# A change to a kernel

A Trainium2 kernel in raw Bass. Each change is traced through the code before it is run; then its result is given, and at the end why.

## The inputs

From the reference program:

~~~python
D_MODEL = 1024
BATCH = 1
SEQ = 256
DEPTH = 2
N_MIXERS = 4
PLE_DIM = 256
EPS = 1e-6
DSA_PATTERNS = ((128, 1), (512, 4), (2048, 16))
DSA_GROUPS = len(DSA_PATTERNS)
DSA_HEADS = 8
DSA_HEAD_DIM = D_MODEL // DSA_HEADS
DSA_IN = DSA_GROUPS * 3 * DSA_HEADS * DSA_HEAD_DIM
MLA_HEADS = D_MODEL // 64
MLA_Q_LORA = D_MODEL // 4
MLA_KV_LORA = D_MODEL // 8
MLA_NOPE = 64
MLA_ROPE = 32
MLA_V = 64
MLA_IN = MLA_Q_LORA + MLA_KV_LORA + MLA_ROPE
MLA_THETA = 10000.0
Q_BLOCK = 128
RET_HEADS = D_MODEL // 256
RET_QK = 256
RET_V = 512
RET_IN = RET_HEADS * (2 * RET_QK + 2 * RET_V)
RET_CHUNK = 128
RET_THETA = 10000.0
SSD_D_INNER = 2 * D_MODEL
SSD_HEAD_DIM = 64
SSD_HEADS = SSD_D_INNER // SSD_HEAD_DIM
SSD_GROUPS = 4
SSD_HEADS_PER_GROUP = SSD_HEADS // SSD_GROUPS
SSD_STATE = 128
SSD_CONV = 4
SSD_CONV_DIM = SSD_D_INNER + 2 * SSD_GROUPS * SSD_STATE
SSD_IN = SSD_D_INNER + SSD_CONV_DIM + SSD_HEADS
SSD_CHUNK = 128
MOE_GROUPS = 4
MOE_EXPERTS_PER_GROUP = 8
~~~

The reference program's inputs, by name, type and shape:

~~~text
x: float32 [1, 256, 1024]
p: float32 [2, 1, 256, 256]
norm_mix: float32 [2, 1024]
norm_moe: float32 [2, 1024]
norm_ple: float32 [2, 1024]
norm_final: float32 [1024]
dsa_w_in: float32 [1024, 9216]
dsa_w_out: float32 [1024, 1024]
mla_w_in: float32 [1024, 416]
mla_q_norm: float32 [256]
mla_w_qb: float32 [256, 1536]
mla_kv_norm: float32 [128]
mla_w_kvb: float32 [128, 2048]
mla_w_out: float32 [1024, 1024]
ret_w_in: float32 [1024, 6144]
ret_gn_w: float32 [2048]
ret_w_out: float32 [2048, 1024]
ssd_w_in: float32 [1024, 5152]
ssd_conv_w: float32 [4, 3072]
ssd_conv_b: float32 [3072]
ssd_dt_bias: float32 [32]
ssd_A_log: float32 [32]
ssd_D: float32 [32]
ssd_norm_w: float32 [2048]
ssd_w_out: float32 [2048, 1024]
moe_w_group: float32 [2, 1024, 4]
moe_b_group: float32 [2, 4]
moe_w_expert: float32 [2, 1024, 32]
moe_b_expert: float32 [2, 32]
moe_w_gate: float32 [2, 32, 1024, 512]
moe_w_up: float32 [2, 32, 1024, 512]
moe_w_down: float32 [2, 32, 512, 1024]
ple_w: float32 [2, 256, 1024]
ple_w_gate: float32 [2, 1024, 1024]
~~~

## The kernel

This version passes the check below. Parts that the changes do not touch are left out, as marked.

~~~python
from contextlib import ExitStack
import numpy as np
import concourse.bass as bass
from concourse import mybir
F32 = mybir.dt.float32
F32R = mybir.dt.float32r
I32 = mybir.dt.int32
U32 = mybir.dt.uint32
ALU = mybir.AluOpType
ACT = mybir.ActivationFunctionType
AX = mybir.AxisListType
P = 128
T = 256
TC = T // P
# ... lines 15 to 32 left out
NG, EPG, NE, FF = 4, 8, 32, 512
NR = NG + NE
CW = 32
CAP = 32
GE = P // CW
NGRP = NE // GE
NSLOT = (NGRP + 1) * P
BODY = 8
ITERS = NE // BODY
# ... lines 42 to 62 left out
class Tiles:
    DSA_OUT = 0
    MOE = [DSA_OUT + 2, 0]
    PLE = [MOE[0] + 3 * NE - len(ASIDE), 0]
# ... lines 67 to 69 left out
    PLE[1] = MOE[1] + 3 * NE - len(ASIDE)
# ... lines 71 to 97 left out
    def used(t):
# ... lines 99 to 105 left out
        if t < Tiles.PLE[l]:
            n = Tiles.number(l, t)
            return ("gate_ready", "up_ready", "down_ready")[n % 3], NE * l + n // 3 + 1
# ... lines 109 to 112 left out
C_EID = C_SLOT + NGRP
C_GID = C_EID + NE
C_COS = C_GID + NE
# ... lines 116 to 118 left out
SCALED = {0: 0, 1: 1, 4: 2}
# ... lines 120 to 124 left out
def shape_constants():
# ... lines 126 to 135 left out
    c[:, C_SLOT:C_SLOT + NGRP] = 1 + p[:, None] + P * np.arange(NGRP)[None, :]
    c[:, C_EID:C_EID + NE] = np.arange(NE)
    c[:, C_GID:C_GID + NE] = np.arange(NE) // EPG
# ... lines 139 to 161 left out
        self.base, self.before, self.per = it * per, self.n, per
# ... lines 163 to 165 left out
def build(nc, x, out, consts, distances, gains, routers, rows, p_t, dsa_w_in, dsa_w_out, mla_w_in, mla_w_qb,
          mla_w_kvb, mla_w_out, moe_w_gate, moe_w_up, moe_w_down, ple_w, ple_w_gate):
    ctx = ExitStack()
    with ctx:
# ... lines 170 to 172 left out
        def S(name):
            if name not in sems:
                sems[name] = ctx.enter_context(nc.semaphore(name))
            return sems[name]
# ... lines 177 to 182 left out
        x_sb = sb("x_sb", [P, TC, D])
        hs, hs_at = sb_at("hs", [P, TC, KD, P])
# ... lines 185 to 243 left out
        hs_flat = hs[:, :, :, :].rearrange("p c k t -> p (c k t)")
# ... lines 245 to 265 left out
        r_em = scratch(8264, TC, NE)
        r_m0 = scratch(8328, TC, NE)
        r_m1 = scratch(8392, TC, NE)
        r_m = scratch(8456, TC, NE)
        r_wo = scratch(8520, TC, NE)
# ... lines 271 to 316 left out
        def bank(b, *dims):
            v = ps[:, b, :]
            return v if not dims else part(v, 0, *dims)
# ... lines 320 to 327 left out
        def by_chunk(v, c):
            return v.rearrange("p k (r c i) -> p k r c i", c=TC, i=PER)[:, :, :, c, :]
        def in_order(v):
            return v.rearrange("p (r i) -> p i r", r=CLASSES)
        def dsa_fills(h, par, dmas):
            return 16 * dmas if isinstance(h, int) and h < 2 else 16 * dmas // 2 * (h - par) + 16 * dmas
        @block.sync
        def _(sp):
            def wait_free(t, more=0):
                if Tiles.free(t) is not None:
                    sem, value = Tiles.free(t)
                    sp.wait_ge(S(sem), value + more)
            def load(t, src, k, n):
                wait_free(t)
                sp.dma_start(tile(t, k, n), src).then_inc(landed[Tiles.slot(t)], 16)
            def load_head(par, h, before=None):
                for g in range(GROUPS):
                    if before is not None:
                        sp.wait_ge(S("qk_ready"), GROUPS * before + g + 1)
                    for w in range(2):
                        alone = before is None and (par, g, w) == (0, 0, 0)
                        sp.dma_start(w_qk[par][g][:, :, w * DH:(w + 1) * DH],
                                     dsa_in_v[g][:, :, w, bass.ds(DH * h, DH)]
                                     ).then_inc(S("first_q_in") if alone else landed_dsa[DTILES * par + g], 16)
                if before is not None:
                    sp.wait_ge(S("v_ready"), TC * before + TC)
                for g in range(GROUPS):
                    sp.dma_start(w_v[par][:, :, g * DH:(g + 1) * DH],
                                 dsa_in_v[g][:, :, 2, bass.ds(DH * h, DH)]
                                 ).then_inc(landed_dsa[DTILES * par + GROUPS], 16)
            for c in range(TC):
                sp.dma_start(x_sb[:, c, :], x[0, c * P:(c + 1) * P, :]).then_inc(S(f"x_in_{c}"), 16)
                if c == 0:
                    sp.dma_start(cst[:, C_ID:C_LOW], consts[:, C_ID:C_LOW]).then_inc(S("ident_in"), 16)
            for h in range(2):
                load_head(h, h)
            for n in range(2):
                load(Tiles.DSA_OUT + n, dsa_out_v[n], KD, 512)
            with sp.Fori(0, HEADS // 2 - 1) as it:
                for par in range(2):
                    load_head(par, 2 * it + 2 + par, before=2 * it + par)
            def expert_weights(l, e, j):
                one = (moe_w_gate, moe_w_up, moe_w_down)[j][l, bass.ds(e, 1), :, :]
                if j == 2:
                    return one.rearrange("e (p j) n -> p (e j) n", p=P)
                return one.rearrange("e (p k) n -> p (e k) n", k=KD)
            def load_expert_tile(l, n, it=0):
                t, j = Tiles.expert(l, n), n % 3
                wait_free(t, BODY * it)
                k, width = (FF // P, D) if j == 2 else (KD, FF)
                sp.dma_start(tile(t, k, width), expert_weights(l, n // 3 + BODY * it, j)
                             ).then_inc(landed[Tiles.slot(t)], 16)
            def load_aside(l, a, piece, rows):
                e = ASIDE[a] // 3
                sp.dma_start(aside[a][piece], moe_w_down[l, e:e + 1, :, :].rearrange("e (p j) n -> p (e j) n", p=P)[:, rows, :]
                             ).then_inc(S(f"aside_{a}_in"), 16)
            def load_experts(l):
                ring_first = [n for n in range(SETTLED) if n not in ASIDE]
                early, late = ring_first[:4 if l == 0 else 6], ring_first[4 if l == 0 else 6:RING]
                for n in early:
                    load_expert_tile(l, n)
                if l == 0:
                    sp.wait_ge(S("o_ready"), HEADS)
                else:
                    sp.wait_ge(S("m_o_ready"), MH // 2)
                load_aside(l, 0, 0, slice(0, 2))
                load_aside(l, 1, 0, slice(0, 2))
                if l == 0:
                    load_aside(l, 0, 1, slice(2, 3))
                else:
                    load_aside(l, 1, 2, slice(3, 4))
                load_expert_tile(l, late[0])
                sp.wait_ge(S("mix_out"), 4 * (l + 1))
                if l == 1:
                    load_aside(l, 0, 1, slice(2, 3))
                load_aside(l, 0, 2, slice(3, 4))
                load_expert_tile(l, late[1])
                load_aside(l, 1, 1, slice(2, 3))
                if l == 0:
                    load_aside(l, 1, 2, slice(3, 4))
                for n in late[2:]:
                    load_expert_tile(l, n)
                sp.wait_ge(S("scattered"), (NGRP + 1) * l + 1)
                sp.dma_start(x_sb[:, :, :], ple_w[l].rearrange("(k p) n -> p k n", p=P)).then_inc(S("p_in"), 16)
                for n in ring_first[RING:]:
                    load_expert_tile(l, n)
                with sp.Fori(0, ITERS - 1) as it:
                    for n in range(SETTLED, SETTLED + 3 * BODY):
                        load_expert_tile(l, n, it)
                for n in range(LOOPED, 3 * NE):
                    load_expert_tile(l, n)
            def load_ple(l):
                for n in range(2):
                    load(Tiles.PLE[l] + n, ple_gate_v[l][n], KD, 512)
            def load_overflow(l):
                sp.wait_ge(S("flag_ready"), l + 1)
                count = sp.value_load(flag[0:1, l:l + 1], min_val=0, max_val=T)
                with sp.If(count > CAP):
                    sp.wait_ge(S("scattered"), (NGRP + 1) * (l + 1))
                    sp.sem_inc(S(f"o_down{l}"), 1)
                    with sp.Fori(0, NE) as e:
                        for j in range(3):
                            if j == 0:
                                sp.wait_ge(S(f"o_down{l}"), e + 1)
                            else:
                                sp.wait_ge(S(f"o_gate{l}" if j == 1 else f"o_up{l}"), TC * e + TC)
                            wide = (moe_w_gate, moe_w_up)[j % 2][l, bass.ds(e, 1), :, :]
                            sp.dma_start(e_wide_d if j == 2 else e_wide, expert_weights(l, e, j) if j == 2 else
                                         wide.rearrange("e (k p) n -> p (e k) n", p=P)
                                         ).then_inc(S(f"o_landed{l}"), 16)
            load_experts(0)
            load_overflow(0)
            load_ple(0)
            load(Tiles.MLA, mla_w_in.rearrange("(k p) n -> p k n", p=P), KD, MLA_IN)
            load(Tiles.MLA + 1, mla_w_qb.rearrange("(k p) n -> p k n", p=P), QL // P, MH * QK)
            load(Tiles.MLA + 2, mla_w_kvb.rearrange("(k p) n -> p k n", p=P), 1, MH * (NOPE + MV))
            for n in range(2):
                load(Tiles.MLA_OUT + n, mla_out_v[n], KD, 512)
            load_experts(1)
            load_overflow(1)
            load_ple(1)
            for c in range(TC):
                for n in range(2):
                    sp.wait_ge(S("final_d" if n else "final_a"), c + 1)
                    sp.dma_start(out[0, c * P:(c + 1) * P, 512 * n:512 * n + 512], x_sb[:, c, 512 * n:512 * n + 512]
                                 ).then_inc(S("stored"), 16)
            sp.wait_ge(S("stored"), 32 * TC)
        @block.gpsimd
        def _(pool):
            pool.dma_start(wts[:, :], gains).then_inc(S("wts_in"), 16)
            pool.memset(gp8, -BIG).then_inc(S("fills"), 1)
            pool.memset(ones, 1.0).then_inc(S("fills"), 1)
            pool.wait_ge(landed_dsa[GROUPS - 1], dsa_fills(0, 0, 2))
            pool.dma_start(cst[:, C_LOW:C_END], consts[:, C_LOW:C_END]).then_inc(S("cst_in"), 16)
            pool.dma_start(a_dist, distances.rearrange("p (c n) -> p c n", c=TC)).then_inc(S("cst_in"), 16)
            pool.dma_start(r_b, rows[0:1, 0:2 * NR].partition_broadcast(P)).then_inc(S("bias_in"), 16)
            for l in range(2):
                if l == 1:
                    pool.wait_ge(S("logits_ready"), TC)
                pool.dma_start(r_w, routers[l].rearrange("p (k n) -> p k n", k=KD)).then_inc(S("router_in"), 16)
                pool.wait_ge(S("router_in"), 16 * (l + 1))
                pool.wait_ge(S("wts_in"), 16)
                pool.tensor_tensor(r_w, r_w, part(wts, W_ROUTER + KD * l, KD).unsqueeze(2).to_broadcast([P, KD, NR]),
                                   ALU.mult).then_inc(S("router_ready"), 1)
                pool.wait_ge(S("mix_out"), 4 * (l + 1))
                pool.iota(e_iota, [[1, NSLOT]], base=1, channel_multiplier=0,
                          allow_small_or_imprecise_dtypes=True).then_inc(S("iota_ready"), 1)
                pool.dma_start(e_pT, p_t[l].rearrange("(k p) t -> p k t", p=P)).then_inc(S("pT_in"), 16)
                if l == 1:
                    pool.wait_ge(S("down_ready"), NE + ASIDE[1] // 3 + 1)
                    pool.dma_start(f_gain, rows[0:1, 2 * NR:2 * NR + D].partition_broadcast(P)
                                   ).then_inc(S("f_gain_in"), 16)
        def proj_bank(par, n):
            return ((GROUPS + TC) * par + n) % 2
        def mix_bank(l, c, n):
            return 6 + n if l == 1 and c == 1 else 2 * c + n
        def wait_x(eng, i, c, n):
            if i == 0:
                eng.wait_ge(S(f"x_in_{c}"), 16)
            else:
                at = 2 * c + n if i in (1, 4) else 2 * n + c
                eng.wait_ge(S("x_added"), 4 * {1: 0, 3: 1, 4: 2, 6: 3}[i] + at + 1)
        @block.scalar
        def _(act):
            def table(func):
                at = next(spare)
# ... lines 494 to 499 left out
            def scale(i, c):
                act.activation(hs[:, c, 4:8, :], x_sb[:, c, :].rearrange("p (t k) -> p k t", k=KD)[:, 4:8, :],
                               ACT.Copy, scale=rstd[:, c:c + 1]).then_inc(S("hs_a"), 1)
# ... lines 503 to 606 left out
            def experts(l):
# ... lines 608 to 615 left out
                with act.Fori(0, ITERS) as it:
                    for i in range(BODY):
                        e = NE * l + BODY * it + i
# ... lines 619 to 621 left out
                        if i % GE == 0:
                            grp = (NGRP + 1) * l + (BODY // GE) * it + i // GE
                            act.wait_ge(S("scattered"), grp + 1)
# ... lines 625 to 632 left out
                count = act.value_load(flag[0:1, l:l + 1], min_val=0, max_val=T)
                with act.If(count > CAP):
                    with act.Fori(0, NE) as e:
# ... lines 636 to 639 left out
                    act.wait_ge(S(f"o_down{l}"), NE + 1)
# ... lines 641 to 645 left out
            def ple(l):
# ... lines 647 to 654 left out
                def take_x(c):
                    act.wait_ge(S("scattered" if c else "scattered_0"), (NGRP + c) * (l + 1))
# ... lines 657 to 768 left out
        def _(dve):
# ... lines 770 to 787 left out
            def scale(i, c):
                dve.tensor_scalar(hs[:, c, 0:4, :], x_sb[:, c, :].rearrange("p (t k) -> p k t", k=KD)[:, 0:4, :],
                                  rstd[:, c:c + 1], None, ALU.mult).then_inc(S("hs_d"), 1)
# ... lines 791 to 910 left out
            def choose(l, c):
# ... lines 912 to 922 left out
                link(dve.max_index(gi8[:, c, :], gm8[:, c, :], gp8[:, c, :]))
                link(dve.tensor_copy(gif[:, c:c + 1], gi8[:, c, 0:1]))
                link(dve.tensor_scalar(r_em[:, c, :], cst[:, C_GID:C_GID + NE], gif[:, c:c + 1], BIG,
                                       ALU.is_equal, ALU.mult))
                link(dve.scalar_tensor_tensor(out=r_em[:, c, :], in0=r_em[:, c, :], scalar=-BIG,
                                              in1=r_lg[:, c, NG:NR], op0=ALU.add, op1=ALU.add))
                link(dve.max(ev8[:, c, :], r_em[:, c, :]))
                link(dve.max_index(ei8[:, c, :], ev8[:, c, :], r_em[:, c, :]))
                link(dve.tensor_copy(ef[:, c, :], ei8[:, c, 0:2]))
                for a, m in enumerate((r_m0, r_m1)):
                    ins = dve.tensor_scalar(m[:, c, :], cst[:, C_EID:C_EID + NE], ef[:, c, a:a + 1], None, ALU.is_equal)
                link(ins)
                dve.tensor_tensor(r_m[:, c, :], r_m0[:, c, :], r_m1[:, c, :], ALU.add).then_inc(S("choice_ready"), 1)
            def one_hot(c, grp):
                slots = e_iota[:, bass.ds(P * grp, P)]
                link(dve.tensor_scalar(e_oneh[:, c, :], slots, slot_of[:, c, 0:1], None, ALU.is_equal))
                return dve.scalar_tensor_tensor(out=e_oneh[:, c, :], in0=slots, scalar=slot_of[:, c, 1:2],
                                                in1=e_oneh[:, c, :], op0=ALU.is_equal, op1=ALU.add)
            def place(l, c):
                dve.wait_ge(S("choice_ready"), TC * l + c + 1)
                dve.wait_ge(S("ranks_ready"), TC * l + c + 1)
                for a, m in enumerate((r_m0, r_m1)):
                    ins = dve.tensor_tensor_reduce(out=r_junk[:, NE * a:NE * a + NE], in0=bank(5)[:, NE * c:NE * c + NE],
                                                   in1=m[:, c, :], scale=1.0, scalar=0.0, op0=ALU.mult,
                                                   op1=ALU.add, accum_out=rr[:, c, a:a + 1])
                link(ins)
                dve.tensor_scalar(fits[:, c, :], rr[:, c, :], float(CAP), None, ALU.is_lt)
                link(dve.scalar_tensor_tensor(out=slot_of[:, c, :], in0=ef[:, c, :], scalar=float(CW), in1=rr[:, c, :],
                                              op0=ALU.mult, op1=ALU.add))
                link(dve.scalar_tensor_tensor(out=slot_of[:, c, :], in0=slot_of[:, c, :], scalar=1.0,
                                              in1=fits[:, c, :], op0=ALU.add, op1=ALU.mult))
                if c == 0:
                    dve.wait_ge(S("iota_ready"), l + 1)
                one_hot(c, 0).then_inc(S("oneh_first"), 1)
            def weigh_choices(l):
                dve.wait_ge(S("dexp_ready"), l + 1)
                dve.wait_ge(S("gsum_ready"), 2 * l + 2)
                link(dve.scalar_tensor_tensor(out=den1, in0=dif, scalar=1.0, in1=gsum, op0=ALU.add, op1=ALU.mult))
                link(dve.reciprocal(w_in[:, :, 0], den1))
                link(dve.tensor_tensor(w_in[:, :, 1], w_in[:, :, 0], dif, ALU.mult))
                link(dve.tensor_tensor(wgt, w_in, fits, ALU.mult))
                link(dve.tensor_tensor(wov, w_in, wgt, ALU.subtract))
            def spilled(l):
                dve.wait_ge(S("counts_ready"), l + 1)
                link(dve.tensor_reduce(cmax[0:1, :], bank(7)[0:1, 0:NE], AX.X, ALU.max))
                dve.tensor_copy(flag[0:1, l:l + 1], cmax[0:1, :]).then_inc(S("flag_ready"), 1)
                for c in range(TC):
                    link(dve.tensor_scalar(r_wo[:, c, :], r_m0[:, c, :], wov[:, c, 0:1], None, ALU.mult))
                    link(dve.scalar_tensor_tensor(out=r_wo[:, c, :], in0=r_m1[:, c, :], scalar=wov[:, c, 1:2],
                                                  in1=r_wo[:, c, :], op0=ALU.mult, op1=ALU.add))
            def overflow_rows(l):
                for c in range(TC):
                    ins = dve.tensor_scalar(r_wo[:, c, :], r_wo[:, c, :], rstd[:, c:c + 1], None, ALU.mult)
                ins.then_inc(S(f"o_x{l}"), 1)
                dve.wait_ge(S(f"o_x{l}"), 1)
                gain = part(wts, W_ROUTER + KD * l, KD)
                dve.tensor_tensor(hT[:, :, :], hT[:, :, :], gain.unsqueeze(2).to_broadcast([P, KD, T]), ALU.mult).then_inc(S(f"o_x{l}"), 1)
            def take_gathered(l, grp, half, buf, src=bank(7, 4, P)):
                gain = part(wts, W_GAIN + (3 * l + 1) * KD, KD)
                dve.wait_ge(S("gathered"), (2 * (NGRP + 1)) * l + 2 * grp + half + 1)
                dve.tensor_tensor(e_xT[buf][:, 4 * half:4 * half + 4, :], src,
                                  gain[:, 4 * half:4 * half + 4].unsqueeze(2).to_broadcast([P, 4, P]),
                                  ALU.mult).then_inc(S("xT_ready"), 1)
            def experts(l):
                i, add = 3 * l + 1, add_mixed(l)
                add(0, 0)
                add(0, 1)
                variance(i, 0)
                unroot(i, 0, 1)
                scale(i, 0)
                take_turned(2 * l, 0)
                add(1, 0)
                choose(l, 0)
                add(1, 1)
                variance(i, 1)
                take_turned(2 * l, 1)
                unroot(i, 1, 2)
                scale(i, 1)
                place(l, 0)
                choose(l, 1)
# ... lines 1003 to 1009 stand in the diff
                    link.enter(it, BODY + (1 + TC) * BODY // GE)
                    for i in range(BODY):
                        e = NE * l + BODY * it + i
                        grp = (BODY // GE) * it + i // GE
                        dve.wait_ge(S("silu_ready"), e + 1)
                        dve.wait_ge(S("up_ready"), e + 1)
                        link(dve.tensor_tensor(e_h.rearrange("p (j m) -> p m j", j=FF // P),
                                               e_sil.rearrange("p (m j) -> p m j", j=FF // P),
                                               bank(5)[:, 0:P].rearrange("p (m j) -> p m j", j=FF // P), ALU.mult))
                        dve.transpose(e_hT, e_h).then_inc(S("hT_ready_e"), 1)
                        if i % GE == GE - 1:
                            dve.wait_ge(S("wt_turned"), NGRP * l + grp + 1)
                            dve.tensor_copy(e_sc, bank(7)[:, 0:T]).then_inc(S("sc_ready"), 1)
                        dve.wait_ge(S("down_ready"), e + 1)
                        if i % GE == 0:
                            dve.wait_ge(S("scattered"), (NGRP + 1) * l + grp + 1)
                        for q in (0, 1):
                            ins = dve.tensor_copy(e_y[CW * (i % GE):CW * (i % GE) + CW, T * q:T * q + T],
                                                  bank(6)[CW * q:CW * q + CW, 0:T])
                        ins.then_inc(S("y_copied_d"), 1)
                        if i % GE == 0:
                            for c in range(TC):
                                one_hot(c, grp + 1).then_inc(S("oneh_ready"), 1)
                        if i % GE in (1, 2):
                            take_gathered(l, grp + 1, i % GE - 1, (i // GE + 1) % 2)
                        if i % GE == 2:
                            for c in range(TC):
                                for a in range(2):
                                    ins = dve.tensor_scalar(e_wt[a][:, c, :], e_iota[:, bass.ds(P * grp, P)],
                                                            slot_of[:, c, a:a + 1], wgt[:, c, a:a + 1],
                                                            ALU.is_equal, ALU.mult)
                            link(ins)
                            dve.tensor_tensor(e_wt[0], e_wt[0], e_wt[1], ALU.add).then_inc(S("wt_ready"), 1)
                link.leave(ITERS)
                count = dve.value_load(flag[0:1, l:l + 1], min_val=0, max_val=T)
                with dve.If(count > CAP):
                    overflow_rows(l)
                    with dve.Fori(0, NE) as e:
                        for c in range(TC):
                            dve.wait_ge(S(f"o_silu{l}"), TC * e + c + 1)
                            dve.wait_ge(S(f"o_up{l}"), TC * e + c + 1)
                            dve.scalar_tensor_tensor(out=o_sil[:, c, :], in0=o_sil[:, c, :],
                                                     scalar=r_wo[:, c, bass.ds(e, 1)], in1=bank(6 + c),
                                                     op0=ALU.mult, op1=ALU.mult).then_inc(S(f"o_h{l}"), 1)
                            dve.wait_ge(S(f"o_turned{l}"), TC * e + c + 1)
                            dve.tensor_copy(o_hT, bank(4, 4, P)).then_inc(S(f"o_hT{l}"), 1)
                    dve.wait_ge(S(f"o_down{l}"), NE + 1)
            def add_ple(l):
                def add(c, n):
                    dve.wait_ge(S("sig_ready"), GATES * l + 2 * n + c + 1)
                    if c == 0 and n == 0:
                        dve.wait_ge(S("pw_copied"), ITERS * (l + 1))
                    g = p_sig[:, c, 512 * n:512 * n + 512]
                    link(dve.tensor_tensor(g, g, p_w[:, c, 512 * n:512 * n + 512], ALU.mult))
                    x_half = x_sb[:, c, 512 * n:512 * n + 512]
                    dve.tensor_tensor(x_half, x_half, g, ALU.add).then_inc(S("x_added"), 1)
                return add
            def ple(l, finish):
                i = 3 * l + 2
                gain = part(wts, W_GAIN + i * KD, KD)
                def low_gate(n, ks):
                    for k in ks:
                        dve.wait_ge(S("g_high"), 2 * KD * l + KD * n + k + 1)
                        dve.scalar_tensor_tensor(out=g_lo[l][n][:, k, :], in0=tile(Tiles.PLE[l] + n, KD, 512)[:, k, :],
                                                 scalar=gain[:, k:k + 1], in1=g_hi[n][:, k, :].bitcast(F32),
                                                 op0=ALU.mult, op1=ALU.subtract).then_inc(S("g_low"), 1)
                def take_x(c):
                    dve.wait_ge(S("scattered" if c else "scattered_0"), (NGRP + c) * (l + 1))
                    dve.tensor_copy(x_sb[:, c, 0:512], bank(2 * c)).then_inc(S("y_taken_d"), 1)
                for c in range(TC):
                    take_x(c)
                for c in range(TC):
                    for b in range(2):
                        dve.wait_ge(S("hT_high"), TC + 2 * TC * l + 2 * c + b + 1)
                        dve.tensor_tensor(hT_lo[:, 4 * b:4 * b + 4, c * P:(c + 1) * P], bank(4 + 2 * c + b, 4, P),
                                          hT_hi[:, c, 4 * b:4 * b + 4, :].bitcast(F32),
                                          ALU.subtract).then_inc(S("hT_low"), 1)
                low_gate(0, range(KD))
                for c in range(TC):
                    dve.wait_ge(S("y_taken_a"), TC * l + c + 1)
# ... lines 1090 to 1237 left out
        def _(pe):
            def turn_rows(i, c):
                if i == 0 and c == 0:
                    pe.wait_ge(S("ident_in"), 16)
                for b in range(2):
                    pe.wait_ge(S("hs_a" if b else "hs_d"), TC * SCALED[i] + c + 1)
                    for k in range(4):
                        mm = pe.transpose(bank(4 + 2 * c + b)[:, k * P:(k + 1) * P], hs[:, c, 4 * b + k, :], ident)
# ... lines 1246 to 1291 left out
                for c in range(TC):
                    pe.wait_ge(S("p_ready"), TC * h + c + 1)
                    if not first:
                        pe.wait_ge(S("pT_copied_d" if c else "pT_copied_a"), h)
                    for j in range(4):
                        mm = pe.transpose(bank(5 + c)[:, j * P:(j + 1) * P], a_s[:, c, j * P:(j + 1) * P], ident)
                    mm.then_inc(S("pT_ready"), 1)
            def weigh(h, buf, first=False):
                pe.wait_ge(S("v_copied"), TC * h + TC)
                pe.wait_ge(S("pT_copied_a"), h + 1)
                pe.wait_ge(S("pT_copied_d"), h + 1)
                if not first:
                    pe.wait_ge(S("o_copied"), h)
                for c in range(TC):
                    keys = [(0, 0), (0, 1), (1, c), (2, c)]
                    for j, (g, kc) in enumerate(keys):
                        mm = pe.matmul(bank(7)[:, c * P:(c + 1) * P], a_v[buf][:, g, kc * P:(kc + 1) * P],
                                       a_pT[:, 4 * c + j, :], start=(j == 0), stop=(j == len(keys) - 1))
                mm.then_inc(S("o_ready"), 1)
            def step(h_att, h_proj, buf, first=False):
                scores(h_att, 1 - buf, first)
                project_qk(h_proj, 0, buf)
                project_qk(h_proj, 1, buf)
                turn(h_att, first)
                project_qk(h_proj, 2, buf)
                weigh(h_att, 1 - buf, first)
                project_v(h_proj, buf)
            for c in range(TC):
                turn_rows(0, c)
            pe.wait_ge(S("hT_high"), TC)
            pe.wait_ge(S("first_q_high"), 1)
            for w, h in ((w_qk_hi[0], hT_hi), (w_qk_hi[0], hT_lo), (w_qk_lo[0][0], hT_hi)):
                if h is hT_lo:
                    pe.wait_ge(S("hT_low"), TC)
                if w is not w_qk_hi[0]:
                    pe.wait_ge(S("w_qk_low"), 1)
                for which in range(2):
                    if w is w_qk_hi[0] and h is hT_hi and which == 1:
                        pe.wait_ge(S("w_qk_high"), 1)
                    for k in range(KD):
                        first = w is w_qk_hi[0] and h is hT_hi and which == 0 and k == 0
                        last = w is not w_qk_hi[0] and k == KD - 1
                        mm = pe.matmul(bank(proj_bank(0, 0))[:, which * T:which * T + T],
                                       w[:, k, which * DH:(which + 1) * DH],
                                       h[:, k, :] if h is hT_lo else h[:, :, k, :], start=first, stop=last,
                                       skip_group_check=True)
            mm.then_inc(S("qk_ready"), 1)
            for g in range(1, GROUPS):
                project_qk(0, g, 0, first=True)
            project_v(0, 0)
            step(0, 1, 1, first=True)
            with pe.Fori(0, HEADS // 2 - 1) as it:
                step(2 * it + 1, 2 * it + 2, 0)
                step(2 * it + 2, 2 * it + 3, 1)
            def mix_part(l, c, n, ks, last=True):
                rows = slice(c * P, (c + 1) * P)
                for k in ks:
                    if l == 0:
                        mm = three_pass(bank(mix_bank(l, c, n)), a_o_hi[:, k, rows], a_o_lo[:, k, rows], w_out_hi[n][:, k, :],
                                        w_out_lo[n][:, k, :], k == 0, k == KD - 1)
                    else:
                        mm = pe.matmul(bank(mix_bank(l, c, n)), m_o[:, k, rows], tile(Tiles.MLA_OUT + n, KD, 512)[:, k, :],
                                       start=(k == 0), stop=(k == KD - 1))
                if last:
                    mm.then_inc(S("mix_out"), 1)
            scores(HEADS - 1, 1)
            pe.wait_ge(S("v_copied"), TC * HEADS)
            pe.wait_ge(S("w_out_low"), 2)
            pe.wait_ge(S("o_low"), 1)
            for n in range(2):
                mix_part(0, 0, n, range(KD - 1), last=False)
            turn(HEADS - 1)
            mix_part(0, 1, 0, range(BESIDE), last=False)
            weigh(HEADS - 1, 1)
            pe.wait_ge(S("o_low"), 2)
            def gather(l, grp, half):
                for k in range(4):
                    for c in range(TC):
                        mm = pe.matmul(bank(7)[:, k * P:(k + 1) * P], hs[:, c, 4 * half + k, :],
                                       e_oneh[:, c, :], start=(c == 0), stop=(c == TC - 1))
# ... lines 1372 to 1378 stand in the diff
            def experts(l):
                i = 3 * l + 1
                low = cst[:, C_LOW:C_LOW + P]
                all_ones = ones.to_broadcast([P, P])
                def logits(c):
                    pe.wait_ge(S("xT_copied_d"), 2 * TC * l + c + 1)
                    pe.wait_ge(S("xT_copied_a"), 2 * TC * l + c + 1)
                    pe.wait_ge(S("router_ready"), l + 1)
                    for k in range(KD):
                        mm = pe.matmul(bank(4)[:, c * NR:(c + 1) * NR], hT[:, k, c * P:(c + 1) * P], r_w[:, k, :],
                                       start=(k == 0), stop=(k == KD - 1))
                    mm.then_inc(S("logits_ready"), 1)
                def count(dst, terms):
                    for n, (w, d) in enumerate(terms):
                        mm = pe.matmul(dst, w, r_m[:, d, :], start=(n == 0), stop=(n == len(terms) - 1))
                    return mm
                def ranks(c):
                    pe.wait_ge(S("choice_ready"), TC * l + c + 1)
                    count(bank(5)[:, NE * c:NE * c + NE], [(all_ones, d) for d in range(c)] + [(low, c)]).then_inc(S("ranks_ready"), 1)
                def seed(c, n):
                    return pe.matmul(bank(2 * c + n), ident, x_sb[:, c, 512 * n:512 * n + 512], start=True, stop=True)
                def turn_added(c):
                    pe.wait_ge(S("x_added"), 8 * l + 2 * c + 2)
                    turn_x(i, c)
                def scaled(c):
                    pe.wait_ge(S("hs_d"), TC * SCALED[i] + c + 1)
                    pe.wait_ge(S("hs_a"), TC * SCALED[i] + c + 1)
                for n in range(2):
                    mix_part(l, 0, n, [KD - 1])
                mix_part(l, 1, 0, range(BESIDE, KD))
                turn_added(0)
                if l == 0:
                    mix_part(l, 1, 1, range(BESIDE), last=False)
                logits(0)
# ... lines 1413 to 1435 stand in the diff
                        t = Tiles.expert(l, 3 * i + j)
                        wait_tile(pe, t)
                    else:
                        t = Tiles.expert(l, 3 * BODY + 3 * i + j)
                        wait_tile(pe, t, (3 * BODY // RING) * (it - 1))
                    return t
                def expert(it, i):
                    first = isinstance(it, int)
# ... lines 1444 to 1459 stand in the diff
                        for c in range(TC):
                            mm = pe.transpose(bank(7)[:, c * P:(c + 1) * P], e_wt[0][:, c, :], ident)
                        mm.then_inc(S("wt_turned"), 1)
                    pe.wait_ge(S("hT_ready_e"), e + 1)
                    if first and 3 * i + 2 in ASIDE:
                        a = ASIDE.index(3 * i + 2)
                        pe.wait_ge(S(f"aside_{a}_in"), 48 * (l + 1))
                        down = [aside[a][0][:, 0, :], aside[a][0][:, 1, :], aside[a][1][:, 0, :], aside[a][2][:, 0, :]]
                    else:
                        t = wait_weights(it, i, 2)
                        down = [tile(t, FF // P, D)[:, j, :] for j in range(FF // P)]
                    for j in range(FF // P):
                        for q in range(4):
                            mm = pe.matmul(bank(6)[CW * q:CW * q + CW, 0:T], e_hT[:, CW * j:CW * j + CW],
                                           down[j][:, T * q:T * q + T],
                                           start=(j == 0), stop=(j == FF // P - 1))
                    mm.then_inc(S("down_ready"), 1)
                    if i == 1:
                        pe.wait_ge(S("flag_ready"), l + 1)
                    if i == GE:
                        pe.wait_ge(S("pT_in"), 16 * (l + 1))
                        pe.wait_ge(S("p_in"), 16 * (l + 1))
                        for c in range(TC):
                            for k in range(PLE // P):
                                mm = pe.matmul(bank(7)[:, T * c:T * c + T], e_pT[:, k, c * P:(c + 1) * P],
                                               x_sb[:, k, bass.ds(T * it, T)], start=(k == 0),
                                               stop=(k == PLE // P - 1))
                        mm.then_inc(S("pw_ready"), 1)
                    if i == GE + 1:
                        pe.wait_ge(S("pw_copied"), ITERS * l + it + 1)
                    if i % GE in (1, 2):
                        pe.wait_ge(S("oneh_ready"), TC * (NGRP * l + grp + 1))
                        pe.wait_ge(S("xT_ready"), xt0 + 2 * grp + 2 + (i % GE - 1))
                        gather(l, grp + 1, i % GE - 1)
                    pe.wait_ge(S("y_copied_d"), e + 1)
                    pe.wait_ge(S("y_copied_a"), e + 1)
                    if i % GE == GE - 1:
                        pe.wait_ge(S("sc_ready"), NGRP * l + grp + 1)
                        for c in range(TC):
                            for n in range(2):
                                mm = pe.matmul(bank(2 * c + n), e_sc[:, c * P:(c + 1) * P],
                                               e_y[:, 512 * n:512 * n + 512], start=False, stop=True,
                                               skip_group_check=True)
                            mm.then_inc(S("scattered" if c == TC - 1 else "scattered_0"), 1)
                for i in range(BODY):
                    expert(0, i)
                with pe.Fori(1, ITERS) as it:
                    for i in range(BODY):
                        expert(it, i)
                pe.wait_ge(S("flag_ready"), l + 1)
                count = pe.value_load(flag[0:1, l:l + 1], min_val=0, max_val=T)
                with pe.If(count > CAP):
                    pe.wait_ge(S(f"o_x{l}"), 2)
                    with pe.Fori(0, NE) as e:
                        for j, b in ((0, 4), (1, 6)):
                            pe.wait_ge(S(f"o_landed{l}"), 16 * (3 * e + j + 1))
                            for c in range(TC):
                                for k in range(KD):
                                    mm = pe.matmul(bank(b + c), hT[:, k, c * P:(c + 1) * P], e_wide[:, k, :],
                                                   start=(k == 0), stop=(k == KD - 1))
                                mm.then_inc(S(f"o_gate{l}" if j == 0 else f"o_up{l}"), 1)
                        pe.wait_ge(S(f"o_landed{l}"), 16 * (3 * e + 3))
                        for c in range(TC):
                            pe.wait_ge(S(f"o_h{l}"), TC * e + c + 1)
                            for j in range(FF // P):
                                mm = pe.transpose(bank(4)[:, j * P:(j + 1) * P],
                                                  o_sil[:, c, :].rearrange("p (m j) -> p j m", j=FF // P)[:, j, :], ident)
                            mm.then_inc(S(f"o_turned{l}"), 1)
                            pe.wait_ge(S(f"o_hT{l}"), TC * e + c + 1)
                            for n in range(2):
                                for j in range(FF // P):
                                    mm = pe.matmul(bank(2 * c + n), o_hT[:, j, :], e_wide_d[:, j, 512 * n:512 * n + 512],
                                                   start=False, stop=True, skip_group_check=True)
                        mm.then_inc(S(f"o_down{l}"), 1)
            def ple(l):
                i = 3 * l + 2
                for c in range(TC):
                    pe.wait_ge(S("y_taken_d"), TC * l + c + 1)
                    pe.wait_ge(S("y_taken_a"), TC * l + c + 1)
                    turn_x(i, c)
# ... lines 1540 to 1756 left out
~~~

## The check

Each version is built for the chip and then run in the instruction-level simulator with its race detector on. The run must end, and the outputs must be finite and agree with the reference within bounds. A version can fail by a data race, a semaphore race, a deadlock, NaN or inf, wrong values, a read of memory that it has not written, or a refusal by the build. The simulator fills memory that was never written with NaN and refuses most reads of bytes that still belong to an earlier tile.

## Change 1, to the kernel above

~~~diff
--- before.py
+++ after.py
@@ -1003,7 +1003,7 @@
                 dve.tensor_tensor(dif, ev8[:, :, 1], ev8[:, :, 0], ALU.subtract).then_inc(S("dif_ready"), 1)
                 place(l, 1)
                 for half in range(2):
-                    take_gathered(l, 0, half, 0, bank(4 if half else 7, 4, P))
+                    take_gathered(l, 0, half, 0, bank(7 if half else 4, 4, P))
                 weigh_choices(l)
                 spilled(l)
                 with dve.Fori(0, ITERS) as it:
@@ -1372,7 +1372,7 @@
                 mm.then_inc(S("gathered"), 1)
             def gather_first(c, half):
                 for k in range(4):
-                    mm = pe.matmul(bank(4 if half else 7)[:, k * P:(k + 1) * P], hs[:, c, 4 * half + k, :],
+                    mm = pe.matmul(bank(7 if half else 4)[:, k * P:(k + 1) * P], hs[:, c, 4 * half + k, :],
                                    e_oneh[:, c, :], start=(c == 0 and k == 0), stop=(c == TC - 1),
                                    skip_group_check=True)
                 return mm
@@ -1413,23 +1413,21 @@
                 mix_part(l, 1, 1, range(BESIDE, KD - 1), last=False)
                 ranks(0)
                 mix_part(l, 1, 1, [KD - 1])
+                seed(0, 0)
                 turn_added(1)
+                seed(0, 1)
                 logits(1)
-                seed(0, 0)
-                seed(0, 1)
                 pe.wait_ge(S("oneh_first"), TC * l + 1)
                 scaled(0)
-                gather_first(0, 0)
-                ranks(1)
                 gather_first(0, 1)
                 seed(1, 0)
+                seed(1, 1).then_inc(S("scattered"), 1)
+                ranks(1)
+                gather_first(0, 0)
                 pe.wait_ge(S("oneh_first"), TC * (l + 1))
                 scaled(1)
                 for half in range(2):
                     gather_first(1, half).then_inc(S("gathered"), 1)
-                seed(1, 1).then_inc(S("scattered"), 1)
-                pe.wait_ge(S("xT_ready"), 2 * (NGRP + 1) * l + 1)
-                count(bank(7)[:, 0:NE], [(all_ones, d) for d in range(TC)]).then_inc(S("counts_ready"), 1)
                 xt0 = 2 * (NGRP + 1) * l
                 def wait_weights(it, i, j):
                     if isinstance(it, int):
@@ -1444,16 +1442,21 @@
                     e = NE * l + BODY * it + i
                     grp = (BODY // GE) * it + i // GE
                     xT = e_xT[(i // GE) % 2][:, :, CW * (i % GE):CW * (i % GE) + CW]
+                    opening = first and i == 0
                     if i % GE == 0:
-                        pe.wait_ge(S("xT_ready"), xt0 + 2 * grp + 2)
+                        pe.wait_ge(S("xT_ready"), xt0 + 2 * grp + (1 if opening else 2))
                     for j, b in ((0, 4), (1, 5)):
                         t = wait_weights(it, i, j)
                         for k in range(KD):
+                            if opening and j == 0 and k == 4:
+                                pe.wait_ge(S("xT_ready"), xt0 + 2)
                             for q in range(4):
                                 mm = pe.matmul(bank(b)[CW * q:CW * q + CW, 0:P], xT[:, k, :],
                                                tile(t, KD, FF)[:, k, P * q:P * q + P],
                                                start=(k == 0), stop=(k == KD - 1))
                         mm.then_inc(S("gate_ready" if j == 0 else "up_ready"), 1)
+                        if opening and j == 0:
+                            count(bank(7)[:, 0:NE], [(all_ones, d) for d in range(TC)]).then_inc(S("counts_ready"), 1)
                     if i % GE == GE - 1:
                         pe.wait_ge(S("wt_ready"), NGRP * l + grp + 1)
                         pe.wait_ge(S("xT_ready"), xt0 + 2 * grp + 4)
~~~

### Trace

1. The hunks in order:
 - DVE `take_gathered` for group 0: half 0 now reads bank 4, half 1 bank 7.
 - PE `gather_first`: the same swap on the writing side.
 - PE `experts`: `seed(0, 0)` and `seed(0, 1)` move around `turn_added(1)`. The c=0 gathers swap order. `seed(1, 1).then_inc(S("scattered"), 1)` moves above `ranks(1)`, the second `oneh_first` wait and `scaled(1)`. The `xT_ready` wait and the count matmul leave this place.
 - PE `expert`: the opening expert waits `xT_ready` at xt0+1, then xt0+2 at k == 4. The count into bank 7 follows its gate.

2. Does the bank swap agree on both sides? `gather_first(1, 0)` completes bank 4 and makes `gathered` 10l+1; `gather_first(1, 1)` completes bank 7 and makes it 10l+2. The DVE waits 10l+0+half+1, so half 0 reads bank 4 after 10l+1 and half 1 reads bank 7 after 10l+2. While the DVE reads bank 4 the PE writes bank 7, a different bank. Writer and reader match.

3. Does the first write to bank 4 meet unread logits? `logits(1)` wrote columns 40 to 79. `ranks(1)` waits `choice_ready` 2l+2, raised at the end of `choose(l, 1)`, which consumes those logits. `gather_first(0, 0)` comes after `ranks(1)`, as the bank 4 gather did before. Bank 7 is written by `gather_first(0, 1)` after `logits(1)`, whose `xT_copied_d` and `xT_copied_a` waits cover the turned chunk 1. The first matmul of each bank has start=True, and the only matmuls between c=0 and c=1 go to banks 2, 3 and 5, or to the other gather bank. The Trainium skill's PSUM page says `first_mm` clears bits only in its own bank, so the partial sums survive.

4. Are the early seeds safe? `seed(0, 0)` follows `turn_added(0)`, which waits `x_added` 8l+2. Both DVE adds of chunk 0 have then read banks 0 and 1 and written x_sb chunk 0. `mix_part(l, 1, 1)` targets bank 3 at l=0 and bank 7 at l=1, so no open group sits in banks 0 or 1. `seed(0, 1)` has the same cover. For c=1, `turn_added(1)` waits 8l+4 before either seed of banks 2 and 3.

5. Opening expert: gate k=0..3 reads e_xT[0] blocks 0..3, written by half 0 and covered by xt0+1. That tick also means the DVE has read bank 4, so gate may write it. k=4..7 waits xt0+2. Up in bank 5 comes after `place(l, 1)` has used the ranks, since that precedes `take_gathered` on the DVE. The count writes bank 7 after xt0+2, when half 1 has been read. No new access here lacks its wait.

6. Can the late count deadlock? The DVE goes `take_gathered`, `weigh_choices`, `spilled`, and waits `counts_ready` l+1. The PE reaches the count after gate 0, needing only xt0+2 and weights. The PE needs `hT_ready_e` for expert 0 only after the count. The next write of bank 7 is the gather at i=1, after `flag_ready` l+1. The cycle does not exist.

7. Who listens for the moved `scattered` increment? The SP has `sp.wait_ge(S("scattered"), (NGRP + 1) * l + 1)` followed by `sp.dma_start(x_sb[:, :, :], ple_w[l]...)`. That is 9l+1, with NGRP=8: exactly the increment on `seed(1, 1)`. This DMA overwrites all of x_sb, so it must follow every reader of x_sb; the last readers on each engine are:
 - PE seeds and turns: earlier in PE order, and matmuls complete in program order by the skill's TensorE page.
 - DVE `scale(i, 1)`: precedes `place(l, 0)` on the DVE, whose `one_hot` gives `oneh_first` 2l+1, awaited before the seed.
 - ACT `scale(i, 1)`: `act.activation(hs[:, c, 4:8, :], x_sb[:, c, :]...)`, raising `hs_a`.

8. What orders the ACT reader? Before the change `seed(1, 1)` stood after `scaled(1)`, that is after `hs_a` TC*SCALED[i]+2: values 4 at l=0 (SCALED[1]=1) and 6 at l=1 (SCALED[4]=2). After it, the PE has only executed `scaled(0)`, with `hs_a` 3 and 5. The `scaled(1)` wait is later in PE order and no longer protects x_sb chunk 1.

9. Could another path give the order? The DVE between `unroot(i, 1, 2)` and the first one-hot runs `scale(i, 1)` and `place(l, 0)`. Those two are printed and, apart from the DVE's own `link` waits, wait only for `choice_ready`, `ranks_ready` and `iota_ready`. The first comes from the DVE, the second from PE `ranks(0)`, the third from Pool after `mix_out`. None depends on ACT having scaled chunk 1. `choose(l, 0)` precedes `unroot(i, 1, 2)`, the step before either engine scales chunk 1 by rstd, so it cannot vouch for that read either. `xT_copied_a`, awaited in `logits(1)`, concerns the copy of the turned chunk, which on the DVE side comes before `unroot`. The ACT body is left out, but no printed wait before the increment names `hs_a` for chunk 1.

10. Does the SP add cover itself? At l=0 it has waited `o_ready`, `mix_out` 4 and tile frees; at l=1 `m_o_ready` and `mix_out` 8. All of these precede the adds and scaling. So the ple_w DMA may write x_sb[:, 1, :] while ACT still reads it for hs[:, 1, 4:8, :]. The DMA sits on an independent queue, and nothing holds it but `scattered`.

11. Weighing: the bank swap, split wait and late count close. The one open pair is ACT's read of x_sb chunk 1 against SP's overwrite, unordered in both layers, first at l=0. A race detector working from ordering should report it even where timing would be kind; wrong values would be only the later consequence. The remaining doubt is the unseen ACT and `unroot` lines. The forecast is a data race on x_sb.

Verdict before the run: it fails with a data race (chance of passing: 12 in 100).

### Result

The version failed with a data race.

~~~text
RaceCondition: Single-core race (core 0)
WRITE(x_sb) without proper synchronization with prior op READ(x_sb) which is Activation instruction #112, but this WRITE is only synchronized with Activation instructions through #111. The current op is SDMA packets on HWDGE queue of SP (qSPDynamicHW) engines 0,1,2,3,4,5,6,7,8,9,10,11,12,13,14,15 (#91 on engine 0).
Prior Instruction I-1016 : ACT Activation wait:S[rstd_ready]>=4 out=[dt.float32@hs_set+1536:[[2048, 128], [1, 512]]] in=[dt.float32@x_sb_set+1028:[[2048, 128], [1, 4], [8, 128]], 0, dt.float32@small_set+135:[[256, 128], [1, 1]], 0] func=ActivationFunctionType.Copy  update:S[hs_a]++1
Current Instruction I-262 :  SP DMACopy wait:S[scattered]>=1 out=[dt.float32@x_sb_set:[[2048, 128], [1024, 2], [1, 1024]]] in=[dt.float32@ple_w_set:[[1024, 128], [131072, 2], [1, 1024]]] queue=qSPDynamicHW mode=Copy oob_is_err=True cce_op=AluOpType.bypass single_packet=False ant_dge_precooked=True  update:S[p_in]+=16
~~~

## Trying a fix

Steps 8 to 11 found this fault. I-1016 is the ACT read of x_sb chunk 1, raising `hs_a`; I-262 is the `ple_w` DMA, waiting only `scattered` 1. An SP wait for `hs_a` 4 and 6 orders them while keeping the early seeds.

~~~diff
--- before.py
+++ after.py
@@ -409,4 +409,5 @@
                     load_expert_tile(l, n)
                 sp.wait_ge(S("scattered"), (NGRP + 1) * l + 1)
+                sp.wait_ge(S("hs_a"), TC * SCALED[3 * l + 1] + TC)
                 sp.dma_start(x_sb[:, :, :], ple_w[l].rearrange("(k p) n -> p k n", p=P)).then_inc(S("p_in"), 16)
                 for n in ring_first[RING:]:
~~~

`SCALED[1]` and `SCALED[4]` give thresholds 4 and 6, the second `hs_a` increment of each expert scaling. The DMA then follows the last ACT read, while `scattered` still covers PE and DVE. ACT scaling needs `x_added` and `rstd`, not this DMA, so no cycle is expected. Later increments come in ACT order. The remaining risk is a left-out consumer that relied on the old, later `scattered`; a pass is likely. Chance of passing: 87 in 100.

The patched version passed the check.

The run confirms that the added `hs_a` wait closes the race; the patched version was not run on a chip. The patch cures the fault and keeps the whole change. It holds the `ple_w` DMA, and the SP loads that stand behind it, until ACT's scaling of chunk 1 is complete. Moving `scaled(1)` above `seed(1, 1)` would be another place to mend. The forecast's "ACT scaling needs `x_added` and `rstd`" rests partly on left-out ACT lines.

## Why change 1 failed

A buffer may be overwritten only when every earlier read of it is ordered before the overwrite; between ACT and a DMA that SP issues that order has to come from a wait, taken directly or through another engine. The check's race detector enforces this rule. The Trainium skill's big-picture page calls unsynchronised access by independent engines a real hazard. Before the change, PE's `scaled(1)` stood ahead of the increment that releases the DMA and carried that order. A chip could put `ple_w` data into `hs`, depending on timing (not run).

The trace in hindsight. The cause named was the right one. Steps 7 and 8 decided it, and both hold.

Step 2 is false in "makes `gathered` 10l+1", "10l+2" and "10l+0+half+1": with NGRP = 8, `(2 * (NGRP + 1)) * l` is 18l, so the values are 18l+1 and 18l+2, and the wait is for 18l+half+1. Step 3 is false in "columns 40 to 79": NR = 4+32 = 36, so `logits(1)` writes columns 36 to 71. Step 10 is false in "All of these precede the adds and scaling": the last `mix_out` increment of a layer follows `turn_added(0)`, `logits(0)` and `ranks(0)` on the PE, so chunk 0's adds come before it, as does the DVE's scaling of chunk 0. What holds is that the waits named there do not cover ACT's scaling of chunk 1. None of these slips touches the finding.

Step 9 rested partly on left-out ACT and `unroot` lines. The message settles that doubt for layer 0, and the patched version passed with only the `hs_a` wait added. No second fault showed.

To carry over. When an increment that releases a buffer to a DMA moves earlier on its engine, list the waits it moves past and check for each earlier read or write of that buffer, on every engine, that its completion is still implied. Here the PE's own reads and the DVE's were still covered and only ACT's was lost.
